# A change to a kernel

A Trainium2 kernel in raw Bass. Each change is traced through the code before it is run; then its result is given, and at the end why.

## The inputs

From the reference program:

~~~python
D_MODEL = 1024
BATCH = 1
SEQ = 256
DEPTH = 2
N_META = 16
Q_BLOCK = 128
ROPE_THETA = 500000.0
RMS_EPS = 1e-6
MLA_HEADS = 8
MLA_NOPE = 64
MLA_ROPE = 32
MLA_V = 64
MLA_Q_RANK = 384
MLA_KV_RANK = 256
DIFF_HEADS = 4
DIFF_DH = 64
DIFF_ROPE = DIFF_DH // 4
D_FF = -(-(8 * D_MODEL) // (3 * 256)) * 256
COL_Q_LAT = MLA_Q_RANK
COL_KV_LAT = MLA_KV_RANK
COL_K_ROPE = MLA_ROPE
COL_DIFF_Q = DIFF_HEADS * 2 * DIFF_DH
COL_DIFF_K = DIFF_HEADS * 2 * DIFF_DH
COL_DIFF_V = DIFF_HEADS * 2 * DIFF_DH
COL_GATE_A = D_MODEL
COL_GATE_B = D_MODEL
IN_COLS = COL_Q_LAT + COL_KV_LAT + COL_K_ROPE + COL_DIFF_Q + COL_DIFF_K + COL_DIFF_V + COL_GATE_A + COL_GATE_B
kernel_name = "hybrid_mla_diffattn_gated_block"
_drawn_inputs = setup_inputs
def setup_inputs(seed: int = 0) -> dict:
    key = jax.random.key(seed)
    ks = jax.random.split(key, 20)
    f32 = jnp.float32
    def w(k, shape, fan_in):
        return jax.random.normal(k, shape, f32) * (fan_in ** -0.5)
    def gain(k, shape):
        return 1.0 + 0.02 * jax.random.normal(k, shape, f32)
    return {
        "x": jax.random.normal(ks[0], (BATCH, SEQ, D_MODEL), f32),
        "meta_tokens": jax.random.normal(ks[1], (N_META, D_MODEL), f32),
        "norm_mix_pre": gain(ks[2], (DEPTH, D_MODEL)),
        "norm_mix_post": gain(ks[3], (DEPTH, D_MODEL)),
        "norm_ffn_pre": gain(ks[4], (DEPTH, D_MODEL)),
        "norm_ffn_post": gain(ks[5], (DEPTH, D_MODEL)),
        "w_in": w(ks[6], (DEPTH, D_MODEL, IN_COLS), D_MODEL),
        "mla_q_norm": gain(ks[7], (DEPTH, MLA_Q_RANK)),
        "mla_kv_norm": gain(ks[8], (DEPTH, MLA_KV_RANK)),
        "mla_w_uq": w(ks[9], (DEPTH, MLA_Q_RANK, MLA_HEADS * (MLA_NOPE + MLA_ROPE)), MLA_Q_RANK),
        "mla_w_ukv": w(ks[10], (DEPTH, MLA_KV_RANK, MLA_HEADS * (MLA_NOPE + MLA_V)), MLA_KV_RANK),
        "w_o_mla": w(ks[11], (DEPTH, MLA_HEADS * MLA_V, D_MODEL), MLA_HEADS * MLA_V),
        "diff_lambda": 0.1 * jax.random.normal(ks[12], (DEPTH, 4, DIFF_DH), f32),
        "diff_subln": gain(ks[13], (DEPTH, 2 * DIFF_DH)),
        "w_o_diff": w(ks[14], (DEPTH, DIFF_HEADS * 2 * DIFF_DH, D_MODEL), DIFF_HEADS * 2 * DIFF_DH),
        "w_out": w(ks[15], (DEPTH, D_MODEL, D_MODEL), D_MODEL),
        "w_gate_up": w(ks[16], (DEPTH, D_MODEL, 2 * D_FF), D_MODEL),
        "w_down": w(ks[17], (DEPTH, D_FF, D_MODEL), D_FF),
    }
def setup_inputs(seed=0):
    import zlib
    import numpy as np
    out = dict(_drawn_inputs(seed))
    spreads = {}
    factors = {'norm_ffn_post': 3.379,
     'mla_q_norm': 8.0,
     'mla_kv_norm': 7.302,
     'diff_lambda': 8.0,
     'diff_subln': 7.788}
    for name, (base, spread) in spreads.items():
        noise = np.random.default_rng([zlib.crc32(name.encode()), seed]).standard_normal(out[name].shape)
        drawn = base * np.exp(spread * noise) if base else spread * noise
        out[name] = __import__('jax').numpy.asarray(drawn.astype(out[name].dtype))
    for name, factor in factors.items():
        out[name] = (out[name] * factor).astype(out[name].dtype)
    return out
~~~

## The kernel

This version passes the check below. Parts that the changes do not touch are left out, as marked.

~~~python
import concourse.bass as bass
from concourse import mybir
from contextlib import ExitStack
import math
import numpy as np
P = 128
D_MODEL, SEQ, DEPTH, N_META = 1024, 256, 2, 16
TOK = SEQ + N_META
MLA_HEADS, NOPE, ROPE, MLA_V = 8, 64, 32, 64
Q_RANK, KV_RANK = 384, 256
DIFF_HEADS, DIFF_DH = 4, 64
DIFF_ROPE = DIFF_DH // 4
# ... lines 13 to 18 left out
KC = D_MODEL // P
QC, KVC = Q_RANK // P, KV_RANK // P
FC = D_FF // P
# ... lines 22 to 25 left out
SLOT = 8 * P
RING, RAW, AHEAD, BANKS = 8, 4, 6, 4
# ... lines 28 to 31 left out
B0, B1, A0, A1 = 0, 272, 272, 416
HEAD_SUMS = 448
E_COLS = A0 + 2 * P
T_A0, T_B0, T_A1, T_B1, T_B2 = 0, 128, 256, 272, 400
PT_COLS = 416
UNITS = DIFF_HEADS + MLA_HEADS
MAPS = 2 * DIFF_HEADS + MLA_HEADS
# ... lines 39 to 44 stand in the diff
    return u < DIFF_HEADS or (u - DIFF_HEADS) % 2 == 1
def token_chunks(t0):
    return [c for c in CH if c[0] >= t0]
NORMS = 7
PRE_MIX, NQ, NKV, NDIFF, POST_MIX, PRE_FFN, POST_FFN = range(NORMS)
PE_ADDS = {POST_MIX, POST_FFN, NORMS + POST_MIX, NORMS + POST_FFN}
LAST_NORM = NORMS * DEPTH - 1
CHUNKS = {PRE_MIX: KC, NQ: QC, NKV: KVC, POST_MIX: KC, PRE_FFN: KC, POST_FFN: KC}
ENDS = {"lat": [1] * 6, "dq": [1] * 4, "dk": [1] * 4, "dv": [1] * 4, "uq": [2, 2, 2], "ukv": [4, 4],
        "gate": [1] * 16, "oa": [2] * 4, "ob": [2] * 4, "out": [1] * 8, "gu": [1] * (2 * FC),
# ... lines 55 to 62 left out
GAIN_COLS = 80
FIRST = 4
X_PARTS = [(0, 1), (1, 2), (2, 4), (4, 6), (6, 8)]
X_OF = [0, 1, 2, 2, 3, 3, 4, 4]
PIECES = [(0, 1), (1, 2), (2, 3), (3, 4), (4, 6), (6, 8)]
# ... lines 68 to 74 left out
        self.slot, self.tile, self.name_of = {}, {}, []
# ... lines 76 to 91 left out
        self.emptied, counts = [], {}
# ... lines 93 to 96 left out
        self.bank, self.before = [], []
# ... lines 98 to 123 left out
def build_trunk(nc: bass.Bass, xT, x_rows, first_weights, weights, lam_in, consts, gain_rows, out):
    f32, f32r, bf16 = mybir.dt.float32, mybir.dt.float32r, mybir.dt.bfloat16
    ALU, ACT, AX = mybir.AluOpType, mybir.ActivationFunctionType, mybir.AxisListType
    plan = Plan()
    ctx = ExitStack()
    with ctx:
        base = -(-nc.sbuf_base // 32) * 32
        def place(at, tensors):
            made = []
            for name, shape, dt in tensors:
                size = int(np.prod(shape[1:])) * (2 if dt == bf16 else 4)
                made.append(nc.alloc_sbuf_tensor_at(name, shape, dt, offset=at))
                at += -(-size // 32) * 32
            return made, at
# ... lines 138 to 148 left out
        (head_rstd,), _ = place(base + 4 * ((RAW + 2 * RING) * SLOT + GAIN_COLS + 4 * KC * TOK + 6 * TOK), [("head_rstd", [P, DIFF_HEADS * TOK], f32)])
        (e_second,), _ = place(base + 4 * ((RAW + 2 * RING) * SLOT + GAIN_COLS + 4 * KC * TOK + 2 * TOK), [("e_second", [P, 2, A1], f32)])
# ... lines 151 to 153 left out
        lat_tmp_at = at - 4 * 3 * TOK
# ... lines 155 to 158 left out
        (q_t, dqk, v_tok, gates), at = place(att0, [
            ("q_t", [P, MLA_HEADS, TOK], f32), ("dqk_t", [P, 8, TOK], f32),
            ("v_tok", [P, 3, 1024], f32), ("gates", [P, 16, TOK], f32)])
        gates_last_at = at - 4 * TOK
        k_t = nc.alloc_sbuf_tensor_at("k_t", [P, MLA_HEADS, TOK], f32, offset=base + 4 * ((RAW + 2 * RING) * SLOT + GAIN_COLS + 3 * KC * TOK))
        lat_at = at
        (lat_hi, lat_lo), at = place(lat_at, [("lat_hi", [P, QC + KVC, TOK], f32r), ("lat_lo", [P, QC + KVC, TOK], f32r)])
        (e_t, pt, ptm), _ = place(lat_at, [("e_t", [P, 2, E_COLS], f32), ("pt", [P, 2, N_META + PT_COLS], f32), ("ptm", [P, UNITS, 16], f32)])
        assert _ <= at
        v_at = at
        (kv_t, dv_t), at = place(v_at, [("kv_t", [P, MLA_HEADS, TOK], f32), ("dv_t", [P, DIFF_HEADS, TOK], f32)])
        (am_hi, am_lo, od), _ = place(v_at, [("am_hi", [P, 4, TOK], f32r), ("am_lo", [P, 4, TOK], f32r),
# ... lines 171 to 176 stand in the diff
        q_rot = gates[:, 4:6, :]
        krope = dv_t[:, 0, :]
        (w_first,), _ = place(att0, [("w_first", [P, FIRST * SLOT], f32)])
        (x_tok, x_sq), _ = place(att0 + 4 * 16 * TOK, [("x_tok", [P, 3, D_MODEL], f32), ("x_sq", [P, 3, D_MODEL], f32)])
        dqk_at = att0 + 4 * MLA_HEADS * TOK
        (od_hi, od_lo), _ = place(dqk_at, [("od_hi", [P, 4, TOK], f32r), ("od_lo", [P, 4, TOK], f32r)])
        (ff_hi, ff_lo, gbuf, ubuf, sbuf_, pbuf), _ = place(att0, [
            ("ff_hi", [P, FC, TOK], f32r), ("ff_lo", [P, FC, TOK], f32r), ("gbuf", [P, 2, TOK], f32),
            ("ubuf", [P, 2, TOK], f32), ("sbuf", [P, 2, TOK], f32), ("pbuf", [P, 2, TOK], f32)])
        (gain_bc, r_tok), _ = place(_, [("gain_bc", [P, D_MODEL], f32), ("r_tok", [P, 2, D_MODEL], f32)])
        assert _ <= nc.sbuf_usable_end
        (o_tok, o_sq), _ = place(base + 4 * ((RAW + 2 * RING) * SLOT + GAIN_COLS + KC * TOK), [("o_tok", [P, 2, D_MODEL], f32), ("o_sq", [P, 2, D_MODEL], f32)])
# ... lines 189 to 217 left out
        ps = [ctx.enter_context(nc.psum_tensor(f"bank{i}", [P, 512], f32)) for i in range(8)]
        def sem(name):
            return ctx.enter_context(nc.semaphore(name))
        piece_in = [sem(f"piece_in{q}") for q in range(len(PIECES))]
        rows_in, row_squared = sem("rows_in"), sem("row_squared")
        piece_hi, piece_lo = sem("piece_hi"), sem("piece_lo")
        raw_in = [sem(f"raw_in{i}") for i in range(RAW)]
        x_in = [sem(f"x_in{q}") for q in range(5)]
        id_in, tables_in, mask_in, lam_loaded, out_done = (sem(n) for n in ("id_in", "tables_in", "mask_in", "lam_loaded", "out_done"))
        hi_ready, lo_ready = sem("hi_ready"), sem("lo_ready")
        pe_done, tile_free, act_free = sem("pe_done"), sem("tile_free"), sem("act_free")
        dve_step = sem("dve_step")
        warm_ready, const_ready, lam_ready, lam_exp = sem("warm_ready"), sem("const_ready"), sem("lam_ready"), sem("lam_exp")
        sq_ready, sq_added = sem("sq_ready"), sem("sq_added")
        norm_sum, norm_std, norm_rec, norm_bc, norm_ready = (sem(n) for n in ("norm_sum", "norm_std", "norm_rec", "norm_bc", "norm_ready"))
        r_ready, h_hi, h_lo = sem("r_ready"), sem("h_hi_ready"), sem("h_lo_ready")
        lat_ready_hi = sem("lat_hi_ready")
        rope_in, rope_done, kr_ready, kr_copied = sem("rope_in"), sem("rope_done"), sem("kr_ready"), sem("kr_copied")
        k_copied, q_placed = sem("k_copied"), sem("q_placed")
        v_ready, v_copied = sem("v_ready"), sem("v_copied")
        v_padded, probs_padded = sem("v_padded"), sem("probs_padded")
# ... lines 239 to 244 stand in the diff
        od_summed = sem("od_summed")
        od_squared, od_ready, od_hi_ready, od_lo_ready = sem("od_squared"), sem("od_ready"), sem("od_hi_ready"), sem("od_lo_ready")
        sig_ready, mix_ready, mix_hi, mix_lo = sem("sig_ready"), sem("mix_ready"), sem("mix_hi"), sem("mix_lo")
        gain_rows_in, r_turned, r_tok_ready = sem("gain_rows_in"), sem("r_turned"), sem("r_tok_ready")
        r_sent = sem("r_sent")
        o_done, o_summed, o_biased, o_rooted, o_scaled, o_inverse, o_ready = (
            sem(n) for n in ("o_done", "o_summed", "o_biased", "o_rooted", "o_scaled", "o_inverse", "o_ready"))
        silu_done, ff_prod, ff_hi_ready, ff_lo_ready = sem("silu_done"), sem("ff_prod"), sem("ff_hi_ready"), sem("ff_lo_ready")
# ... lines 253 to 255 left out
        def key_rotary_weights(n):
            raw = w_raw[:, n % RAW, 0:KC * ROPE].rearrange("p (k c) -> p k c", k=KC)
            return raw, w_hi[:, n % RING, 0:2 * KC * ROPE].rearrange("p (k c) -> p k c", k=KC)
        def bank_of(t):
            return plan.bank[t]
        def emptied(engine, t, more=0):
            by, count = plan.emptied[t]
            engine.wait_ge(act_free if by == "act" else tile_free, count + more)
        def head_blocks(l):
            return DIFF_HEADS * (TOK - T0(l)) // 32
        def maps_of(u):
# ... lines 267 to 272 stand in the diff
            return N_META if b >= 2 * DEPTH - 1 else 0
        @block.sync
        def _(sp):
            def load(n, width, i=None, per=0):
                m = n if i is None else n + per * i
                if n >= FIRST + RAW:
                    sp.wait_ge(lo_ready, m - RAW + 1)
                src = weights[bass.ds(m * P, P), 0:width] if i is not None else weights[m * P:(m + 1) * P, 0:width]
                sp.dma_start(w_raw[:, n % RAW, 0:width], src).then_inc(raw_in[n % RAW], 16)
            for i, (a, b) in enumerate(PIECES):
                if a in (0, 1, 2, 4, 6):
                    q = X_OF[a]
                    xs = slice(GAIN_COLS + a * TOK if a else 0, GAIN_COLS + X_PARTS[q][1] * TOK)
                    sp.dma_start(x_sb[:, xs], xT[:, xs]).then_inc(x_in[q], 16)
                if i >= 2:
                    ws = slice(FIRST * P * a, FIRST * P * b)
                    sp.dma_start(w_first[:, ws], first_weights[:, ws]).then_inc(piece_in[i], 16)
            load(4, SLOT)
            load(5, SLOT)
            load(6, SLOT)
            sp.dma_start(x_tok[:, 1:3, :], x_rows[:, D_MODEL:].rearrange("p (c d) -> p c d", c=2)).then_inc(rows_in, 16)
            sp.dma_start(x_tok[0:N_META, 0, :], x_rows[0:N_META, 0:D_MODEL]).then_inc(rows_in, 16)
            load(7, SLOT)
            sp.dma_start(cst[:, 0:P], consts[:, 0:P]).then_inc(id_in, 16)
            sp.dma_start(cst[:, P:], consts[:, 512:C_ALL]).then_inc(tables_in, 16)
            sp.dma_start(stage, consts[:, P:512 + P].rearrange("p (a b) -> p a b", a=2)[:, :, 0:256]).then_inc(mask_in, 16)
            sp.dma_start(lam_raw, lam_in).then_inc(lam_loaded, 16)
            first = FIRST + RAW
# ... lines 301 to 306 stand in the diff
                        load(first + j, SLOT, i, RING)
                for n in range(first + whole * RING, end):
                    load(n, SLOT)
                if l < DEPTH - 1:
                    with sp.Fori(0, KC // 2) as i:
                        for j in range(RING):
                            load(d0 + j, DOWN_SPLIT[j % 4] * P, i, RING)
                    first = d0 + 4 * KC
            sp.wait_ge(pe_done, plan.tile_done[plan.tile[DEPTH - 1, "out", KC - 1]])
            sp.dma_start(gain_bc[:, :], gain_rows).then_inc(gain_rows_in, 16)
            for c in range(2):
                for n in range(2):
                    cols = slice(n * HALF, (n + 1) * HALF)
                    sp.wait_ge(o_ready, 2 * c + n + 1)
                    sp.dma_start(out[c * P:(c + 1) * P, cols], o_tok[:, c, cols]).then_inc(out_done, 16)
            sp.wait_ge(out_done, 16 * 4)
        @block.scalar
        def _(act):
            def split(n, i=None, per=0):
# ... lines 326 to 328 left out
                act.wait_ge(raw_in[n % RAW], 16 * (n // RAW) + v)
                if n >= RING:
                    act.wait_ge(pe_done, plan.slot_done[n - RING] + u)
# ... lines 332 to 335 left out
                act.activation(w_hi[:, n % RING, :], w_raw[:, n % RAW, :], ACT.Copy).then_inc(hi_ready, 1)
# ... lines 337 to 347 left out
            def latent_root(K, bank, width, t0):
# ... lines 349 to 352 left out
                for c in range(n):
                    mm = act.activation(std[K % 2][:, c:c + 1], ps[bank][:, c:c + 1], ACT.Sqrt, bias=eps_h[:, c + 3 - n:c + 4 - n], scale=1.0 / width)
                mm.then_inc(norm_std, 1)
            def latent_eps(K):
                act.wait_ge(norm_std, K + 1)
                act.activation(eps_h, std[K % 2][:, 0:len(CH)], ACT.Square, scale=math.sqrt(EPS)).then_inc(eps_ready, 1)
            def latent(l, i):
                c0 = T0(l) if i < QC else 0
# ... lines 361 to 367 stand in the diff
            def root(K, bank, width, t0, heads=1, col=0):
                act.wait_ge(norm_sum, K)
                if K >= 2:
                    act.wait_ge(norm_rec, K - 1)
                n = heads * len(token_chunks(t0))
                act.activation(std[K % 2][:, 0:n], ps[bank][:, col:col + n], ACT.Sqrt, bias=eps, scale=1.0 / width).then_inc(norm_std, 1)
# ... lines 374 to 388 left out
            def piece_split(i):
                act.wait_ge(piece_in[i], 16)
                a, b = PIECES[i]
                ins = act.activation(w_hi[:, 0:FIRST, a * P:b * P], piece_of(w_first, a, b), ACT.Copy)
                if b == KC:
                    ins.then_inc(hi_ready, FIRST)
                else:
                    ins.then_inc(piece_hi, 1)
# ... lines 397 to 422 left out
            for l in range(DEPTH):
                t0, K0 = T0(l), NORMS * l
                S = lambda name, i=0: plan.slot[l, name, i]
                TL = lambda name, i=0: plan.tile[l, name, i]
# ... lines 427 to 442 left out
                act.activation(k_t[64:96, :, :], krope[64:96, None, :].to_broadcast([32, MLA_HEADS, TOK]), ACT.Copy).then_inc(kr_ready, 1)
                for n in range(S("dq") + 4, S("dk") + 4):
                    split(n + HI_AHEAD)
                for st, i in TURNS:
# ... lines 447 to 453 left out
                    if st == "ukv":
                        for h in range(4 * i, 4 * i + 4):
                            emptied(act, TL("ukv", h))
                            act.activation(k_t[0:64, h, :], kv_t[0:64, h, :], ACT.Copy).then_inc(k_copied, 1)
                def v_evac(g):
# ... lines 459 to 461 left out
                    for c, (a, b) in enumerate(KEYS):
                        n = b - a
                        if g == 0:
                            act.activation(v_tok[0:n, c, 0:512], ps[4 + c][0:n, :], ACT.Copy).then_inc(v_copied, 1)
# ... lines 466 to 471 stand in the diff
                            scale = DIFF_SCALE if u < DIFF_HEADS else pscale[:, part:part + 1]
                            last = act.activation(e[:, a:b], ps[bank][:, a:b], ACT.Exp, bias=mx[u % 2][:, s + part:s + part + 1],
                                                  scale=scale, accum_out=sm[u % 2][:, s + part:s + part + 1])
                        last.then_inc(exp_ready, 1)
                def hi_out(u):
                    if not ends_product(u):
                        return
                    act.wait_ge(pv_ready, PRODUCTS * l + products_to(u))
                    if u < DIFF_HEADS:
                        act.activation(od[:, u, t0:], ps[7][:, t0:TOK], ACT.Copy).then_inc(out_copied, 1)
# ... lines 482 to 488 stand in the diff
                    u = i - 4
                    if u < 0:
                        split(S("gate") + i + HI_AHEAD)
# ... lines 492 to 500 left out
                        elif l == 0:
                            act.wait_ge(meta_shift, 1)
                            act.activation(pm[:, 1, 0:128], pm[:, 0, 0:128], ACT.Exp, scale=pscale[0:16, 2:3])
                            act.activation(pm[:, 1, 128:256], pm[:, 0, 128:256], ACT.Exp, scale=DIFF_SCALE).then_inc(meta_exp, 1)
                        continue
# ... lines 506 to 513 stand in the diff
                        act.wait_ge(probs_padded, 1)
                        act.activation(ptm[0:16, :, :], ps[7][0:16, 256:256 + 16 * UNITS].rearrange("p (a b) -> p a b", a=UNITS), ACT.Copy).then_inc(meta_copied, 1)
                    if u == UNITS - 1:
                        act.activation(idle_act, eps, ACT.Sqrt)
                    if u == 5:
# ... lines 519 to 524 stand in the diff
                act.activation(head_std[:, 0:n], ps[6][:, HEAD_SUMS:HEAD_SUMS + n], ACT.Sqrt, bias=eps, scale=1.0 / (2 * DIFF_DH)).then_inc(norm_std, 1)
                hi_out(UNITS - 1)
                for q in range(4):
                    emptied(act, TL("gate") + 4 * q + 3)
# ... lines 529 to 531 left out
                for i in range(2, 4):
                    split(S("oa") + i + HI_AHEAD)
                    for d in range(2 * i - 4, 2 * i - 2):
                        act.wait_ge(od_ready, DIFF_HEADS * l + d + 1)
# ... lines 536 to 596 left out
            for k in range(FC):
# ... lines 598 to 601 left out
                elif 6 <= k < 14:
                    b = k - 6
                    act.wait_ge(r_sent, 16 * 4)
                    rows = r_tok[32 * (b % 4):32 * (b % 4) + 32, b // 4, :].rearrange("p (m j) -> p m j", j=32)
                    act.dma_start(rows, tokens[b]).then_inc(r_tok_ready, 16)
# ... lines 607 to 616 left out
        def _(pool):
# ... lines 618 to 638 left out
            for l in range(DEPTH):
# ... lines 640 to 647 left out
                pool.memset(v_tok[:, 2, :], 0.0).then_inc(v_padded, 1)
                pool.wait_ge(v_padded, l + 1)
                rope_add(l, 1, dqk[:, 0:4, t0:], rot["dq"][:, :, t0:])
                pool.wait_ge(pe_done, plan.tile_done[plan.tile[l, "ukv", MLA_HEADS - 1]])
                rope_add(l, 2, dqk[:, 4:8, :], rot["dk"])
                rope_add(l, 3, q_rot[:, :, t0:], rot["uq"][:, :, t0:])
                pool.wait_ge(rope_done, 4 * (l + 1))
                if l == 0:
                    pool.memset(ptm[:, :, :], 0.0)
# ... lines 657 to 666 stand in the diff
                    pool.tensor_tensor(od[:, d, t0:], head_rstd[:, d * w:(d + 1) * w], od[:, d, t0:], ALU.mult).then_inc(od_ready, 1)
                for m in range(KC):
                    emptied(pool, plan.tile[l, "ob", m])
                    pool.tensor_tensor(gates[:, 8 + m, t0:], gates[:, 8 + m, t0:], gates[:, m, t0:], ALU.add).then_inc(mix_ready, 1)
                sum_squares(K0 + POST_MIX, t0)
                sum_squares(K0 + PRE_FFN, t0)
                def product(j, i=None):
                    o = 0 if i is None else RING * i
# ... lines 675 to 680 left out
                    pool.tensor_tensor(pbuf[:, j % 2, t0:], sbuf_[:, j % 2, t0:], ubuf[:, j % 2, t0:], ALU.mult).then_inc(ff_prod, 1)
# ... lines 682 to 690 left out
        def _(dve):
            steps = [0]
            def step(ins):
                steps[0] += 1
                ins.then_inc(dve_step, 1)
                return steps[0]
            def after(v):
                dve.wait_ge(dve_step, v)
# ... lines 699 to 718 left out
            def evac(t, dst, factor, rows=slice(0, P), t0=0):
                dve.wait_ge(pe_done, plan.tile_done[t])
                dve.tensor_tensor(dst, ps[bank_of(t)][rows, t0:TOK], factor, ALU.mult).then_inc(tile_free, 1)
            def lo_part(b, c, g, l, t0):
                dve.wait_ge(h_hi, KC * b + c + 1)
                dve.scalar_tensor_tensor(out=hl[:, c, t0:], in0=r[:, c, t0:], scalar=gain[:, l, g + c:g + c + 1],
                                         in1=hh[:, c, t0:].bitcast(f32), op0=ALU.mult, op1=ALU.subtract).then_inc(h_lo, 1)
            def residual(b, K, gp, lp, t0):
                parts, made = (tres, rstd_q), {}
                def product(c):
                    if c >= 2:
                        dve.wait_ge(r_ready, KC * (b - 1) + c - 1)
                    ins = dve.scalar_tensor_tensor(out=parts[c % 2][:, t0:], in0=y[:, c, t0:], scalar=gain[:, lp, gp + c:gp + c + 1],
# ... lines 732 to 758 left out
            def piece_split(i):
# ... lines 760 to 764 left out
                ins = dve.tensor_tensor(w_lo[:, 0:FIRST, a * P:b * P], piece_of(w_first, a, b), w_hi[:, 0:FIRST, a * P:b * P].bitcast(f32), ALU.subtract)
# ... lines 766 to 795 left out
                emptied(dve, plan.tile[0, "ukv", MLA_HEADS - 1])
# ... lines 797 to 809 left out
            for l in range(DEPTH):
                t0, K0 = T0(l), NORMS * l
                S = lambda name, i=0: plan.slot[l, name, i]
                TL = lambda name, i=0: plan.tile[l, name, i]
# ... lines 814 to 841 left out
                def query_scales(K, n):
                    dve.wait_ge(norm_rec, K + 1)
                    col = rec[K % 2]
# ... lines 845 to 896 left out
                def gate(i):
                    evac(TL("gate") + i, gates[:, i, t0:], rstd_h[:, t0:], t0=t0)
                def negmax(u):
                    U = UNITS * l + u
                    if U >= 2:
                        dve.wait_ge(probs_ready, U - 1)
                    for m, (bank, _, s) in enumerate(maps_of(u)):
                        dve.wait_ge(scores_ready, MAPS * l + first_map(u) + m + 1)
                        dve.reduce_max(mx[u % 2][:, s:s + 1], ps[bank][:, B0:B1], AX.X)
                        v = step(dve.reduce_max(mx[u % 2][:, s + 1:s + 2], ps[bank][:, A0:A1], AX.X))
                        after(v)
                        if u < DIFF_HEADS:
                            dve.tensor_scalar(mx[u % 2][:, s:s + 2], mx[u % 2][:, s:s + 2], -DIFF_SCALE, None, ALU.mult).then_inc(negmax_ready, 1)
                        else:
                            dve.tensor_tensor(mx[u % 2][:, s:s + 2], mx[u % 2][:, s:s + 2], nscale, ALU.mult).then_inc(negmax_ready, 1)
                def probs(u):
                    M = MAPS * l + first_map(u)
                    s = sm[u % 2]
                    e = maps_of(u)[0][1]
# ... lines 916 to 925 stand in the diff
                    v = step(dve.reciprocal(s[:, 2:4], s[:, 2:4]))
                    after(v)
                    v = step(dve.tensor_scalar(s[:, 2:4], s[:, 2:4], neglam[:, l:l + 1], None, ALU.mult))
                    after(v)
                    for part, (a, b), done in ((1, (A0, A1), probs_first), (0, (B0, B1), probs_ready)):
                        dve.scalar_tensor_tensor(out=e[:, a:b], in0=e_second[:, u % 2, a:b], scalar=s[:, 2 + part:3 + part],
                                                 in1=e[:, a:b], op0=ALU.mult, op1=ALU.add).then_inc(done, 1)
                def out_part(u):
                    if u >= DIFF_HEADS and ends_product(u):
                        k = (u - DIFF_HEADS) // 2
                        dve.wait_ge(out_hi, MLA_HEADS // 2 * l + k + 1)
                        dve.tensor_tensor(am_lo[:, k, t0:], ps[7][:, t0:TOK], am_hi[:, k, t0:].bitcast(f32),
                                          ALU.subtract).then_inc(out_copied, 1)
                for i in range(16):
                    u = i - 4
                    if u < 0:
# ... lines 942 to 946 left out
                        if i == 3 and l == 0:
# ... lines 948 to 959 left out
                            after(v)
                            v = step(dve.tensor_tensor(m3(pm[:, 2, :]), m3(pm[:, 1, :]), mxm[:, :, None].to_broadcast([16, 16, 16]), ALU.mult))
                            after(v)
# ... lines 963 to 965 left out
                        gate(i)
                        continue
                    if u:
# ... lines 969 to 976 stand in the diff
                        dve.wait_ge(od_squared, l + 1)
                        dve.tensor_reduce(head_part[:, 0:n], od_sq[:, 0:32 * n].rearrange("p (b j) -> p b j", j=32), AX.X, ALU.add, apply_transpose=True).then_inc(od_summed, 1)
                K = K0 + NDIFF
                n = head_blocks(l)
                dve.wait_ge(norm_std, K + 1)
# ... lines 982 to 987 stand in the diff
                        dve.wait_ge(sig_ready, 4 * l + m // 4 + 1)
                    evac(TL("oa") + m, gates[:, m, t0:], gates[:, m, t0:], t0=t0)
                    if m in (4, 5):
                        for d in (2 * m - 8, 2 * m - 7):
                            dve.wait_ge(od_hi_ready, DIFF_HEADS * l + d + 1)
                            dve.scalar_tensor_tensor(out=od_lo[:, d, t0:], in0=od[:, d, t0:], scalar=gsub[:, l:l + 1],
                                                     in1=od_hi[:, d, t0:].bitcast(f32), op0=ALU.mult, op1=ALU.subtract).then_inc(od_lo_ready, 1)
# ... lines 995 to 1026 left out
                def pair(j, i=None, first=False):
# ... lines 1028 to 1033 left out
                    for k, buf in ((0, gbuf), (1, ubuf)):
# ... lines 1035 to 1037 left out
                        dve.tensor_tensor(buf[:, j % 2, t0:], ps[bank_of(t + k + (0 if i is None else RING))][:, t0:TOK], rstd_h[:, t0:], ALU.mult).then_inc(tile_free, 1)
# ... lines 1039 to 1042 left out
                    if l == DEPTH - 1 and i is None and j >= 2:
                        for c in (2 * j - 4, 2 * j - 3):
                            dve.transpose(turned[:, c::KC, :], r[:, c, N_META:].rearrange("p (b i) -> p b i", i=32)).then_inc(r_turned, 1)
# ... lines 1046 to 1086 left out
        def _(pe):
# ... lines 1088 to 1100 left out
            def tile(t, n, at, width, src, t0, i=None, per=0, inside=None):
                bank_free(t, i, per)
                for k, (a, b) in enumerate(src):
                    if inside and k in inside:
                        inside[k]()
                    mm = block(t, n, at + k * width, width, a, b, t0, k == 0, k == len(src) - 1, ahead=0 if i is None else per)
                mm.then_inc(pe_done, 1)
            def first_tiles(tiles, ready):
# ... lines 1109 to 1111 left out
                hi_sem, lo_sem, base = ready
                def low(k):
                    pe.wait_ge(lo_sem, base + k + 1)
                    for t, n, src, t0 in tiles:
                        mm = pe.matmul(ps[bank_of(t)][:, t0:TOK], w_hi[:, n % RING, k * P:(k + 1) * P], src[k][1],
# ... lines 1117 to 1128 left out
            def start_tiles(src):
                for i, (a, b) in enumerate(PIECES):
# ... lines 1131 to 1146 left out
                    for k in range(a, b):
                        for t in range(FIRST):
                            mm = pe.matmul(ps[t][:, :TOK], w_lo[:, t, k * P:(k + 1) * P], src[k][0], start=False, stop=k == KC - 1)
                            if k == KC - 1:
                                mm.then_inc(pe_done, 1)
            def key_rotary_tile(t, n, src):
                bank_free(t)
                pe.matmul(ps[bank_of(t)][0:2 * ROPE, 0:TOK], w_hi[:, n % RING, 0:2 * ROPE], src[0][0], start=True, stop=False)
                for k, (x_hi, x_lo) in enumerate(src):
                    at = 2 * ROPE * k
                    pe.matmul(ps[bank_of(t)][0:ROPE, 0:TOK], w_hi[:, n % RING, at:at + ROPE], x_lo, start=False, stop=False)
                    if k:
                        mm = pe.matmul(ps[bank_of(t)][0:2 * ROPE, 0:TOK], w_hi[:, n % RING, at:at + 2 * ROPE], x_hi, start=False, stop=k == KC - 1)
                mm.then_inc(pe_done, 1)
            def first_spread():
                pe.wait_ge(id_in, 16)
                pe.wait_ge(norm_rec, 1)
                for c, (a, _) in enumerate(CH):
                    mm = pe.transpose(ps[7][:, 64 + a:64 + a + P], rec[0][:, c:c + 1].to_broadcast([P, P]), ident)
                mm.then_inc(norm_bc, 1)
            def sums(a, bank, col, srcs, count=True, last_ready=None):
                chunks = token_chunks(a)
                for s, src in enumerate(srcs):
                    if s:
                        last_ready()
                    for c, (t_a, _) in enumerate(chunks):
                        last = s == len(srcs) - 1 and c == len(chunks) - 1
                        mm = pe.matmul(ps[bank][:, col + c:col + c + 1], src[:, t_a:t_a + P], ones, start=s == 0 and c == 0, stop=last)
# ... lines 1175 to 1184 left out
            def spread(K, bank, t0, col=0, count=True):
                for c, (a, _) in enumerate(token_chunks(t0)):
                    mm = pe.transpose(ps[bank][:, 64 + a:64 + a + P], rec[K % 2][:, col + c:col + c + 1].to_broadcast([P, P]), ident)
# ... lines 1188 to 1202 left out
            for l in range(DEPTH):
                t0, K0 = T0(l), NORMS * l
                S = lambda name, i=0: plan.slot[l, name, i]
                TL = lambda name, i=0: plan.tile[l, name, i]
# ... lines 1207 to 1245 left out
                            tile(TL("ukv", h), n, (h % 4) * KVC * P, P, kvsrc, 0)
                def v_transposes(g):
# ... lines 1248 to 1255 left out
                    for c, (a, b) in enumerate(KEYS):
                        for s in range(4):
                            if g == 0:
                                mm = pe.transpose(ps[4 + c][0:b - a, s * P:(s + 1) * P], dv_t[:, s, a:b], ident)
                            else:
                                mm = pe.transpose(ps[4 + c][0:b - a, s * MLA_V:(s + 1) * MLA_V], kv_t[NOPE:, 4 * (g - 1) + s, a:b], ident[NOPE:, NOPE:])
                    mm.then_inc(v_ready, 1)
# ... lines 1263 to 1267 left out
                def keys_ready():
# ... lines 1269 to 1271 left out
                    pe.wait_ge(k_copied, MLA_HEADS * (l + 1))
                def meta_rows():
# ... lines 1274 to 1276 left out
                    for m, (q, k) in enumerate(maps):
                        mm = pe.matmul(ps[7][0:16, 16 * m:16 * m + 16], q, k[:, 0:16], start=False, stop=m == 15)
                        if m == 11:
                            mm.then_inc(meta_half, 1)
                            pe.wait_ge(meta_half, 1)
                    mm.then_inc(meta_scores, 1)
                def meta_transposes():
                    pe.wait_ge(meta_probs, 1)
                    for u in range(UNITS):
                        m = 8 + u if u < DIFF_HEADS else u - DIFF_HEADS
                        mm = pe.matmul(ps[7][0:16, 256 + 16 * u:272 + 16 * u], pm[:, 2, 16 * m:16 * m + 16], ident[0:16, 0:16],
                                       start=True, stop=True)
                    mm.then_inc(meta_pt, 1)
# ... lines 1290 to 1308 left out
                def transposes(u):
                    if u < DIFF_HEADS:
                        pe.wait_ge(probs_first, DIFF_HEADS * l + u + 1)
                    else:
                        pe.wait_ge(probs_ready, UNITS * l + u + 1)
                    if u == 0:
                        pe.wait_ge(probs_padded, l + 1)
                    e = maps_of(u)[0][1]
                    for end, src in ((T_A1 + 16, A0 + P), (T_A0 + P, A0), (T_B2 + 16, B0 + 2 * P), (T_B0 + P, B0), (T_B1 + P, B0 + P)):
                        if u < DIFF_HEADS and end == T_B2 + 16:
                            pe.wait_ge(probs_ready, UNITS * l + u + 1)
# ... lines 1320 to 1328 stand in the diff
                        pe.wait_ge(meta_placed, u + 1)
                    if u < DIFF_HEADS:
                        parts = [(u, 0, P, P * u)]
                    else:
                        col = P * (DIFF_HEADS + (u - DIFF_HEADS) // 2)
# ... lines 1334 to 1344 stand in the diff
                    inside = None
                    if u == -1:
                        inside = {4: first_scores}
                    elif u == 0 and l == 0:
                        inside = {2: meta_transposes}
                    slot_ready(S("gate") + i)
                    tile(TL("gate") + i, S("gate") + i, 0, P, late, t0, inside=inside)
# ... lines 1352 to 1362 stand in the diff
                            keys_ready()
                            if l == 0:
                                pe.wait_ge(const_ready, 2)
                                meta_rows()
                def first_output_tiles(src):
                    def chunk(m, k):
                        mm = block(TL("oa") + m, S("oa") + m // 2, (m % 2 * 4 + k) * P, P, *src[k], t0, k == 0, k == 3)
                        if k == 3:
                            mm.then_inc(pe_done, 1)
                    def heads_ready(k):
                        pe.wait_ge(out_copied, PRODUCTS * l + DIFF_HEADS + k + 1)
# ... lines 1374 to 1388 left out
                def two_half_tiles(st, src, chunk_ready):
# ... lines 1390 to 1392 left out
                    for k in range(4):
                        chunk_ready(k)
                        for m in range(2):
                            mm = block(TL(st) + m, S(st), (m * 4 + k) * P, P, *src[k], t0, k == 0, k == 3)
                            if k == 3:
                                mm.then_inc(pe_done, 1)
# ... lines 1399 to 1405 left out
                two_half_tiles("ob", src, lambda k: pe.wait_ge(od_lo_ready, DIFF_HEADS * l + k + 1))
# ... lines 1407 to 1427 left out
                for m in range(KC):
# ... lines 1429 to 1431 left out
                    for j, cnt in enumerate(DOWN_SPLIT):
                        n = d0 + 4 * m + j
                        slot_ready(n)
                        for q in range(cnt):
                            if m == 0:
                                pe.wait_ge(ff_lo_ready, FC * l + k + 1)
                            mm = block(t, n, q * P, P, ff_hi[:, k, t0:], ff_lo[:, k, t0:], t0, k == 0, k == FC - 1)
# ... lines 1439 to 1442 left out
            def part(k, c, n):
                at, n0 = N_META + P * c, (d0 + k) % RING
# ... lines 1445 to 1453 left out
            for k in range(FC - TAIL):
                slot_ready(d0 + k)
                pe.wait_ge(ff_lo_ready, FC * (DEPTH - 1) + k + 1)
                for c in range(2):
                    for n in range(2):
                        mm = part(k, c, n)
                mm.then_inc(pe_done, 1)
            for k in range(FC - TAIL, FC):
                slot_ready(d0 + k)
                pe.wait_ge(ff_lo_ready, FC * (DEPTH - 1) + k + 1)
                for n in range(2):
                    mm = part(k, 0, n)
                    if k == FC - 1:
                        mm.then_inc(o_done, 1)
            for n in range(2):
                for k in range(FC - TAIL, FC):
                    mm = part(k, 1, n)
# ... lines 1471 to 1492 left out
def pack_weights(w_in, w_uq, w_ukv, w_oa, w_ob, w_out, w_gu, w_down):
    plan = Plan()
# ... lines 1495 to 1498 left out
    def put(n, parts):
        at = 0
# ... lines 1501 to 1503 left out
    for l in range(DEPTH):
        S = lambda name, i=0: plan.slot[l, name, i]
# ... lines 1506 to 1515 left out
        for h in range(MLA_HEADS):
            at = (h % 4) * KVC * P
# ... lines 1518 to 1538 left out
def kernel(x, meta_tokens, norm_mix_pre, norm_mix_post, norm_ffn_pre, norm_ffn_post, w_in, mla_q_norm,
# ... lines 1540 to 1556 left out
    first = packed[0:FIRST * P].reshape(FIRST, P, SLOT)
    first = np.concatenate([first[:, :, a * P:b * P].transpose(1, 0, 2).reshape(P, -1) for a, b in PIECES], axis=1)
# ... lines 1559 to 1562 left out
    ins = [nc.dram_tensor(k, v.shape, f32, kind="ExternalInput").ap() for k, v in arrays.items()]
# ... lines 1564 to 1567 left out
~~~

## The check

Each version is built for the chip and then run in the instruction-level simulator with its race detector on. The run must end, and the outputs must be finite and agree with the reference within bounds. A version can fail by a data race, a semaphore race, a deadlock, NaN or inf, wrong values, a read of memory that it has not written, or a refusal by the build. The simulator fills memory that was never written with NaN and refuses most reads of bytes that still belong to an earlier tile. The race detector takes semaphore waits and drains, with what follows from them, as order. Queue order serves between TensorE's matmuls and transposes, except in the row-tile case below; on another engine it does not order a compute instruction's write after an earlier compute instruction's read, whatever the distance. It also counts as data races, when nothing orders them, two engines on one PSUM bank and 32-partition quadrant, reads included; two matmuls from different row tiles of one tiling mode into one bank and quadrant; and two Pool instructions in which different Q7 cores both read or both write the same 16 partitions, the cores being counted from each operand's start partition. A wait on an engine's compute instruction covers its earlier compute instructions. Most reads of SBUF or PSUM bytes last written under another tensor's name are refused, padding included.

## Change 1, to the kernel above

~~~diff
--- before.py
+++ after.py
@@ -39,6 +39,12 @@
 PRODUCTS = DIFF_HEADS + MLA_HEADS // 2
 def first_map(u):
     return 2 * u if u < DIFF_HEADS else u + DIFF_HEADS
+MOVED = range(DIFF_HEADS, UNITS - 2)
+MOVES = 4
+def moved_to(l, u):
+    return len(MOVED) * l + u - MOVED[0] + 1
+def turned_to(l, u):
+    return (UNITS - len(MOVED)) * l + (u if u < MOVED[0] else u - len(MOVED)) + 1
 def products_to(u):
     return u + 1 if u < DIFF_HEADS else DIFF_HEADS + (u - DIFF_HEADS) // 2 + 1
 def ends_product(u):
@@ -171,6 +177,11 @@
                                              ("od", [P, DIFF_HEADS, TOK], f32)])
         assert _ <= at
         (b_t,), at = place(at, [("b_t", [P, 4, TOK], f32)])
+        (pt_a,), _ = place(base + 4 * ((RAW + 2 * RING) * SLOT + GAIN_COLS + 4 * KC * TOK + 6 * TOK), [("pt_a", [P, 2, N_META + PT_COLS], f32)])
+        (pt_b0,), _ = place(lat_at + 4 * (2 * E_COLS + 2 * (N_META + PT_COLS) + 16 * UNITS), [("pt_b0", [P, N_META + PT_COLS], f32)])
+        assert _ <= lat_at + 4 * 10 * TOK
+        (pt_b1,), _ = place(lat_tmp_at + 4 * TOK, [("pt_b1", [P, N_META + PT_COLS], f32)])
+        moved = nc.dram_tensor("moved", (DEPTH * len(MOVED) * A1, P), f32).ap()
         (pm,), _ = place(lat_tmp_at, [("pm", [16, 3, 256], f32)])
         (maskmb,), _ = place(gates_last_at, [("maskmb", [16, 256], bf16)])
         rot = {"dq": b_t, "dk": gates[:, 8:12, :], "uq": gates[:, 6:8, :]}
@@ -239,6 +250,7 @@
         meta_half, meta_scores, meta_shift, meta_exp = (sem(n) for n in ("meta_half", "meta_scores", "meta_shift", "meta_exp"))
         meta_probs, meta_pt, meta_copied, meta_placed = sem("meta_probs"), sem("meta_pt"), sem("meta_copied"), sem("meta_placed")
         probs_first = sem("probs_first")
+        probs_turned, probs_sent, probs_landed, edges_padded = sem("probs_turned"), sem("probs_sent"), sem("probs_landed"), sem("edges_padded")
         scores_ready, negmax_ready, exp_ready, probs_ready = (sem(n) for n in ("scores_ready", "negmax_ready", "exp_ready", "probs_ready"))
         pt_ready, pt_copied, pv_ready, out_hi, out_copied = (sem(n) for n in ("pt_ready", "pt_copied", "pv_ready", "out_hi", "out_copied"))
         eps_ready = sem("eps_ready")
@@ -267,6 +279,12 @@
             if u < DIFF_HEADS:
                 return [(4, e_t[:, u % 2, :], 0), (5, e_second[:, u % 2, :], 2)]
             return [(4 + u % 2, e_t[:, u % 2, :], 0)]
+        def probs_of(u):
+            if u not in MOVED:
+                return pt[:, u % 2, :]
+            return pt_a[:, u % 2, :] if (u - MOVED[0]) // 2 % 2 == 0 else (pt_b0, pt_b1)[u % 2][:, :]
+        def moved_rows(l, u):
+            return moved[(moved_to(l, u) - 1) * A1:moved_to(l, u) * A1, :]
         def T0(l):
             return 0 if l < DEPTH - 1 else N_META
         def boundary_from(b):
@@ -301,6 +319,34 @@
             for l in range(DEPTH):
                 d0 = plan.slot[l, "down", 0]
                 end = d0 if l < DEPTH - 1 else plan.slots
+                def send_probs(u):
+                    sp.wait_ge(probs_turned, moved_to(l, u))
+                    to = moved_rows(l, u).rearrange("(b k) q -> k b q", k=32)
+                    for g in range(4):
+                        sp.dma_start(to[:, :, 32 * g:32 * g + 32], e_second[32 * g:32 * g + 32, u % 2, :].rearrange("p (b q) -> p b q", q=32)).then_inc(probs_sent, 16)
+                def fetch_probs(u):
+                    if u == MOVED[0]:
+                        sp.wait_ge(edges_padded, l + 1)
+                    if u >= MOVED[0] + 4:
+                        sp.wait_ge(pv_ready, PRODUCTS * l + products_to(u - 4))
+                    sp.wait_ge(probs_sent, 16 * MOVES * moved_to(l, u))
+                    p, rows = probs_of(u), moved_rows(l, u)
+                    sp.dma_start(p[:, N_META + T_B0:].rearrange("p (c q) -> p c q", c=2)[:, :, 0:P], rows[B0:B0 + 2 * P, :].rearrange("(c k) q -> k c q", c=2)).then_inc(probs_landed, 16)
+                    sp.dma_start(p[:, N_META + T_A0:N_META + T_A0 + P], rows[A0:A0 + P, :]).then_inc(probs_landed, 16)
+                    for at, row in ((T_A1, A0 + P), (T_B2, B0 + 2 * P)):
+                        sp.dma_start(p[0:16, N_META + at:N_META + at + 16], rows[row:row + 16, P - 16:]).then_inc(probs_landed, 16)
+                at = plan.slot[l, "gate", 14] + MOVED[0]
+                whole = (at - first) // RING
+                with sp.Fori(0, whole) as i:
+                    for j in range(RING):
+                        load(first + j, SLOT, i, RING)
+                for n in range(first + whole * RING, at):
+                    load(n, SLOT)
+                for u in MOVED:
+                    load(at + u - MOVED[0], SLOT)
+                    send_probs(u)
+                    fetch_probs(u)
+                first = at + len(MOVED)
                 whole = (end - first) // RING
                 with sp.Fori(0, whole) as i:
                     for j in range(RING):
@@ -361,7 +407,8 @@
                 t, K = plan.tile[l, "lat", i], NORMS * l + (NQ if i < QC else NKV)
                 act.wait_ge(pe_done, plan.tile_done[t])
                 if l and i == 0:
-                    act.wait_ge(pt_ready, UNITS * l)
+                    act.wait_ge(pt_ready, turned_to(0, UNITS - 1))
+                    act.wait_ge(probs_landed, 16 * MOVES * moved_to(0, MOVED[-1]))
                 square(K, i if i < QC else i - QC, ps[bank_of(t)][:, c0:TOK], c0)
                 act.activation(lat_hi[:, i, c0:], ps[bank_of(t)][:, c0:TOK], ACT.Copy,
                                scale=gain[:, l, G_Q + i:G_Q + i + 1]).then_inc(lat_ready_hi, 1)
@@ -466,6 +513,8 @@
                         else:
                             act.activation(v_tok[0:n, c, 512 + 256 * (g - 1):768 + 256 * (g - 1)], ps[4 + c][0:n, 0:256], ACT.Copy).then_inc(v_copied, 1)
                 def exps(u):
+                    if u - 2 in MOVED:
+                        act.wait_ge(probs_turned, moved_to(l, u - 2))
                     for m, (bank, e, s) in enumerate(maps_of(u)):
                         act.wait_ge(negmax_ready, MAPS * l + first_map(u) + m + 1)
                         for part, (a, b) in enumerate(((B0, B1), (A0, A1))):
@@ -482,7 +531,9 @@
                         return
                     act.activation(am_hi[:, (u - DIFF_HEADS) // 2, t0:], ps[7][:, t0:TOK], ACT.Copy).then_inc(out_hi, 1)
                 def pt_evac(u):
-                    act.wait_ge(pt_ready, UNITS * l + u + 1)
+                    if u in MOVED:
+                        return
+                    act.wait_ge(pt_ready, turned_to(l, u))
                     b = u % 2
                     act.activation(pt[:, b, N_META:], ps[6][:, 0:PT_COLS], ACT.Copy).then_inc(pt_copied, 1)
                 for i in range(16):
@@ -506,8 +557,10 @@
                     exps(u)
                     if u >= 1:
                         pt_evac(u - 1)
-                    if u >= 2:
+                    if 2 <= u < DIFF_HEADS + 2:
                         hi_out(u - 2)
+                    elif u - 3 in MOVED:
+                        hi_out(u - 3)
                     split(S("gate") + i + HI_AHEAD)
                     if u == 0 and l == 0:
                         act.wait_ge(meta_pt, 1)
@@ -519,6 +572,7 @@
                         act.wait_ge(out_copied, PRODUCTS * l + DIFF_HEADS)
                         w = TOK - t0
                         act.activation(od_sq[:, 0:DIFF_HEADS * w].rearrange("p (a b) -> p a b", a=DIFF_HEADS), od[:, :, t0:], ACT.Square).then_inc(od_squared, 1)
+                hi_out(MOVED[-1])
                 pt_evac(UNITS - 1)
                 act.wait_ge(norm_sum, K0 + NDIFF)
                 n = head_blocks(l)
@@ -657,10 +711,18 @@
                 pool.memset(e_t[:, :, A1:E_COLS], 0.0).then_inc(probs_padded, 1)
                 if l == 0:
                     pool.wait_ge(meta_copied, 1)
+                else:
+                    emptied(pool, plan.tile[l, "ukv", MLA_HEADS - 1])
+                for p in (probs_of(MOVED[0]), probs_of(MOVED[1]), pt_b0, pt_b1):
+                    ins = pool.memset(p[:, N_META + T_A1:].rearrange("p (c q) -> p c q", q=16)[:, ::(T_B2 - T_A1) // 16, :], 0.0)
+                ins.then_inc(edges_padded, 1)
+                if l == 0:
                     for u in range(UNITS):
-                        if u >= 2:
-                            pool.wait_ge(pv_ready, products_to(u - 2))
-                        pool.tensor_copy(pt[:, u % 2, 0:N_META], ptm[:, u, :]).then_inc(meta_placed, 1)
+                        if u - (2 if u not in MOVED else 4) in (0, 1, 4, 5):
+                            pool.wait_ge(pv_ready, products_to(u - (2 if u not in MOVED else 4)))
+                        if u >= UNITS - 2:
+                            pool.wait_ge(pv_ready, DIFF_HEADS)
+                        pool.tensor_copy(probs_of(u)[:, 0:N_META], ptm[:, u, :]).then_inc(meta_placed, 1)
                 pool.wait_ge(norm_bc, K0 + NDIFF + 1)
                 for d in range(DIFF_HEADS):
                     w = TOK - t0
@@ -916,10 +978,16 @@
                     dve.wait_ge(exp_ready, M + 1)
                     v = step(dve.reciprocal(s[:, 0:2], s[:, 0:2]))
                     after(v)
-                    step(dve.tensor_scalar(e[:, B0:B1], e[:, B0:B1], s[:, 0:1], None, ALU.mult))
+                    v = step(dve.tensor_scalar(e[:, B0:B1], e[:, B0:B1], s[:, 0:1], None, ALU.mult))
                     ins = dve.tensor_scalar(e[:, A0:A1], e[:, A0:A1], s[:, 1:2], None, ALU.mult)
                     if u >= DIFF_HEADS:
                         ins.then_inc(probs_ready, 1)
+                        if u in MOVED:
+                            after(v)
+                            dve.wait_ge(probs_ready, UNITS * l + u + 1)
+                            if u - 2 in MOVED:
+                                dve.wait_ge(probs_sent, 16 * MOVES * moved_to(l, u - 2))
+                            dve.transpose(e_second[:, u % 2, :], e[:, 0:A1]).then_inc(probs_turned, 1)
                         return
                     step(ins)
                     dve.wait_ge(exp_ready, M + 2)
@@ -969,8 +1037,8 @@
                         negmax(u)
                     split(S("gate") + i + AHEAD)
                     probs(u)
-                    if u >= 2:
-                        out_part(u - 2)
+                    if u - 3 in MOVED:
+                        out_part(u - 3)
                     gate(i)
                     if u == 6:
                         n = head_blocks(l)
@@ -982,6 +1050,7 @@
                 dve.reciprocal(head_rec[:, 0:n], head_std[:, 0:n]).then_inc(norm_rec, 1)
                 dve.wait_ge(norm_rec, K + 1)
                 dve.transpose(head_rstd[:, 0:32 * n].rearrange("p (b j) -> p b j", j=32), head_rec[:, 0:n, None].to_broadcast([P, n, 32])).then_inc(norm_bc, 1)
+                out_part(MOVED[-1])
                 out_part(UNITS - 1)
                 for m in range(KC):
                     if m % 4 == 0:
@@ -1320,9 +1389,10 @@
                         mm = pe.transpose(ps[6][:, end - P:end], e[:, src:src + P], ident)
                     mm.then_inc(pt_ready, 1)
                 def pv(u):
-                    pe.wait_ge(pt_copied, UNITS * l + u + 1)
-                    if not ends_product(u):
-                        return
+                    if u in MOVED:
+                        pe.wait_ge(probs_landed, 16 * MOVES * moved_to(l, u))
+                    else:
+                        pe.wait_ge(pt_copied, turned_to(l, u))
                     if l or u:
                         pe.wait_ge(out_copied, PRODUCTS * l + products_to(u) - 1)
                     if l == 0:
@@ -1334,11 +1404,11 @@
                         parts = [(u - 1, 0, MLA_V, col), (u, MLA_V, P, col + MLA_V)]
                     first_at = 0 if l == 0 else N_META
                     for unit, a, b, col in parts:
-                        pe.matmul(ps[7][a:b, first_at:TOK], v_tok[:, 0, col:col + b - a], pt[:, unit % 2, first_at:N_META + T_A1], start=True, stop=False)
+                        pe.matmul(ps[7][a:b, first_at:TOK], v_tok[:, 0, col:col + b - a], probs_of(unit)[:, first_at:N_META + T_A1], start=True, stop=False)
                     for unit, a, b, col in parts:
-                        pe.matmul(ps[7][a:b, 128:TOK], v_tok[:, 1, col:col + b - a], pt[:, unit % 2, N_META + T_A1:N_META + T_B2], start=False, stop=False)
+                        pe.matmul(ps[7][a:b, 128:TOK], v_tok[:, 1, col:col + b - a], probs_of(unit)[:, N_META + T_A1:N_META + T_B2], start=False, stop=False)
                     for unit, a, b, col in parts:
-                        mm = pe.matmul(ps[7][a:b, 256:TOK], v_tok[:, 2, col:col + b - a], pt[:, unit % 2, N_META + T_B2:], start=False, stop=True)
+                        mm = pe.matmul(ps[7][a:b, 256:TOK], v_tok[:, 2, col:col + b - a], probs_of(unit)[:, N_META + T_B2:], start=False, stop=True)
                     mm.then_inc(pv_ready, 1)
                 for i in range(16):
                     u = i - 4
@@ -1352,11 +1422,14 @@
                     if u >= 0:
                         if u < UNITS - 1:
                             scores(u + 1)
-                        if u:
+                        if 0 < u <= DIFF_HEADS:
                             pv(u - 1)
+                        elif u - 2 in MOVED and ends_product(u - 2):
+                            pv(u - 2)
                         if u == UNITS - 2:
                             head_sums()
-                        transposes(u)
+                        if u not in MOVED:
+                            transposes(u)
                     elif i < 3:
                         v_transposes(i)
                         if i == 2:
~~~

### Trace

1. The hunks, in order.
   - Constants: `MOVED` = units 4..9, `MOVES` = 4, counters `moved_to` (6 per layer) and `turned_to` (6 per layer).
   - Buffers: `pt_a` (over `head_rstd`), `pt_b0` (over the latent area), `pt_b1` (over `pm`), DRAM `moved`.
   - Semaphores: `probs_turned`, `probs_sent`, `probs_landed`, `edges_padded`.
   - Helpers `probs_of`, `moved_rows`.
   - SP: `send_probs`, `fetch_probs`, loads split around them.
   - ACT: waits in `latent` and `exps`, `pt_evac` skips moved units, `hi_out` at lag 3, `hi_out(9)` after the loop.
   - Pool: edge memsets, new waits around the meta copies.
   - DVE: block transpose into `e_second`, `out_part` at lag 3, `out_part(9)` after the loop.
   - PE: `pv` waits on `probs_landed` or `pt_copied`, runs at lag 2; `transposes` skips moved units.

2. Is the layout right? The DVE transpose works in 32×32 blocks, so `e_second[32g+k, 32b+q]` = `e[32g+q, 32b+k]`. The send puts that at `moved[32b+k, 32g+q]`, which is key row, query column. The fetch from `p[:, N_META + T_B0:]` spans columns 144..431, two groups of 144, keeping 144..271 (T_B0) and 288..415 (T_B1 = 272, plus 16). T_A0 lands at 16..143. The edges land at 272..287 and 416..431 from rows 400..415 and 256..271, queries 112..127. Everything agrees with the old PSUM layout.

3. Are edge rows 16..127 written? The memset views columns 272..431 as ten groups of 16 with step (400-256)//16 = 9, so groups 0 and 9, on all partitions, for both halves of `pt_a` and for `pt_b0` and `pt_b1`. Units 8 and 9 reuse the same halves, and the DMAs never touch those rows. `sp.wait_ge(edges_padded, l + 1)` puts the first fetch after the zeros.

4. Overlaps. `e_second` ends at 2·272+832 = 1376 floats, below `pt_a` at 1632. `pt_b0` runs 2112..2544, inside 2720. `pt_b1` shares bytes with `pm`, but Pool passes `meta_copied`, which follows the PE read of `pm`. `pt_a` against the later `head_rstd` write: ACT's `hi_out(9)` waits for that product before `norm_std` is raised, and DVE waits on `norm_std`. The other lines around `lat_tmp_at` are left out.

5. Meta copies, l = 0. Units 2, 3 wait for products 1, 2; units 4, 5 likewise; 6 and 7 wait for nothing (fresh buffers); 8 and 9 wait for product 5, the last read of `pt_a`; 10 and 11 wait for product 4, the last read of `pt`. Product 5 needs `meta_placed` 6, which comes before, so there is no cycle.

6. DVE transpose. `e` part B is covered by `after(v)`, part A by the `probs_ready` wait. Overwriting `e_second[u%2]`: for units 4 and 5 the earlier reads are DVE's own in units 2 and 3, and the `probs_ready` wait covers earlier DVE instructions; for 6..9 the DMA read is covered by `probs_sent` of u-2. ACT's rewrite of `e_t` waits on `probs_turned` of u-2. Each of these has a line.

7. Do SP's waits stall the weight loads into a cycle? Load for u=6 is slot gate0+20 and wants the DVE split of gate0+16, made at DVE iteration u=6 before `probs(6)`. `fetch_probs(8)` wants product 5, made by PE at u=7. PE needs nothing that SP loads after that before u=7. No cycle shows in the printed lines.

8. Is `probs_sent` unambiguous? Four sends raise it by 64. SP itself waits for 64·`moved_to` in `fetch_probs` before it issues the next unit's sends. So no increment of a later unit can stand in, and DVE's wait for u-2 is sound too.

9. Is `probs_landed` treated the same way? A fetch has one T_B DMA, one T_A DMA and two edge DMAs, again 64. PE waits `16 * MOVES * moved_to(l, u)`: at u=7 it runs `pv(5)` and waits for 128, meaning units 4 and 5. Nothing in SP waits on `probs_landed`. After issuing fetch 5, SP goes to `load`, `send_probs(6)` and `fetch_probs(6)`. Fetch 6 waits only for `probs_sent` ≥ 192; the `pv_ready` test starts at u ≥ 8.

10. Does another chain hold fetch 6 back until PE has passed 128? Scores 6 are issued by PE at u=5. ACT `exps(6)` and DVE `probs(6)` depend on `negmax`, `probs_turned` of unit 4 and `probs_sent` of unit 4. DVE's and ACT's outputs of product 5 come at their iteration u=8. None of these needs fetch 5 landed. So fetches 5 and 6 (and 7) can be in flight together, before PE's wait at u=7. For 4, 5, 6: with unit 4 giving 64 and unit 5 only part of its 64, increments of unit 6 can bring the count to 128.

11. Could the shared SP queue order them? The Trainium skill (DMA: Bandwidth & Descriptors) states that completion is not FIFO per issuing engine, and that two DMAs in flight on one semaphore let a wait pass before the earlier one has landed; it asks for one semaphore per in-flight slot. HWDGE also posts the unused engines' part of the 16 at once: the edge DMA has 16 partitions, but the rule holds for any split. So the wait for 128 can be met by different increments. `pv(7)` waiting for 256 has the same defect with fetch 8, which is released by product 5, not 6. `pv(9)` at 384 is a layer total and is sound; so is the `latent` wait.

12. A removed wait. The old `pv(10)` waited for `pt_copied` and returned; it stood between `transposes(10)` and `transposes(11)`. Now PE at u=11 runs `pv(9)`, which waits on `probs_landed` and `out_copied`, then `transposes(11)` writes `ps[6]`. ACT reads `ps[6]` for unit 10 in `pt_evac(10)` after `exps(11)`. `probs_ready` of unit 11 follows `exps(11)`, not the copy. A link could come only through DVE's split of gate0+21 before `probs(11)`, if ACT's split of that slot is made after `pt_evac(10)`. That needs `HI_AHEAD` = 6; its value is left out. With a larger value, this is a data race on bank 6.

13. Lag changes elsewhere. `pv(7)` at u=9 waits for `out_copied` 5; `out_part(5)` is at DVE u=8, after ACT `hi_out(5)` at u=8, after product 5 at PE u=7. `pv(11)` waits `turned_to` = 6 copies per layer (units 0..3, 10, 11). The counts agree.

14. Weighing. The layout, the padding and most reuse are closed. Step 11's defect lies in the order itself, in layer 0 at unit 7, and is met before step 12's, which is at unit 11 and rests on an unseen constant. The version is expected to be stopped by a semaphore race on `probs_landed`; a data race is the second possibility.

Verdict before the run: it fails with a semaphore race (chance of passing: 14 in 100).

### Result

The version failed with a data race.

~~~text
PsumBankConflict: PSUM bank conflict (core 0): PE WRITE(bank6) and the earlier Activation READ(bank6) both use PSUM bank 6, partitions 0-31, and nothing orders them: the earlier instruction is Activation instruction #157 and engine PE is only synchronized with Activation instructions through #156.
Prior Instruction I-1102 : ACT Activation wait:S[pt_ready]>=5 out=[dt.float32@pt_80_set+16:[[864, 128], [1, 416]]] in=[dt.float32@bank6_set:[[512, 128], [1, 416]], 0, 1, 0] func=ActivationFunctionType.Copy  update:S[pt_copied]++1
Current Instruction I-5797 :  PE Matmult wait:S[probs_ready]>=12 out=[dt.float32@bank6_set+144:[[512, 128], [1, 128]]] in=[dt.float32@cst_64_set:[[1344, 128], [1, 128]], dt.float32@e_t_79_set+928:[[1056, 128], [1, 128]]] start_tensor_calc=True stop_tensor_calc=True is_transpose=True tile_size=(128, 128) tile_position=(0, 0) 
~~~

## Trying a fix

Step 12 found it: activation #157 is `pt_evac(10)` (`pt_ready` >= 5), and the matmul waiting on `probs_ready` >= 12 is `transposes(11)`, in bank 6. `transposes` must await the previous copy. Separately, step 11's `probs_landed` race remains; the SP wait mends it.

~~~diff
--- before.py
+++ after.py
@@ -330,4 +330,6 @@
                     if u >= MOVED[0] + 4:
                         sp.wait_ge(pv_ready, PRODUCTS * l + products_to(u - 4))
+                    if moved_to(l, u) > 1:
+                        sp.wait_ge(probs_landed, 16 * MOVES * (moved_to(l, u) - 1))
                     sp.wait_ge(probs_sent, 16 * MOVES * moved_to(l, u))
                     p, rows = probs_of(u), moved_rows(l, u)
@@ -1383,4 +1385,6 @@
                     if u == 0:
                         pe.wait_ge(probs_padded, l + 1)
+                    if l or u:
+                        pe.wait_ge(pt_copied, turned_to(l, u) - 1)
                     e = maps_of(u)[0][1]
                     for end, src in ((T_A1 + 16, A0 + P), (T_A0 + P, A0), (T_B2 + 16, B0 + 2 * P), (T_B0 + P, B0), (T_B1 + P, B0 + P)):
~~~

For unit 11 the PE wait asks for five copies, so `pt_evac(10)` precedes the write; that copy needs `exps(11)`, whose scores PE issued at unit 10, so no cycle appears. Each fetch now starts after the previous 64 increments, which SP's own earlier DMAs supply. The remaining risk is a hidden fault later, in layer 1 or in regions whose left-out lines reuse `e_second` or `pt_b1`. Chance of passing: 77 in 100.

The patched version passed the check.

The run confirms the PE wait on `pt_copied`, though not on a chip. It cures the fault; only unit 11 needs it. It does not show that the SP wait was needed: full `probs_sent` already covered the previous fetch, so "step 11's `probs_landed` race remains" is wrong and that hunk only repeats an order that was there. "Each fetch" also excepts layer 0's unit 4, which the guard skips.

## Why change 1 failed

The deciding rule, in the check and in the Trainium skill's PSUM page, is that two engines on one bank and quadrant need an order, reads included. Before the change, `pv(10)` supplied it by waiting before its early return; for units 1 to 3 and 10 a `pv` call still does, and for layer 1's unit 0 it is `pv(11)`, whose call is among the left-out lines. On a chip the overlap would raise `PSUM_COLLISION`, or the copy could take unit 11's data; how often is not run.

The trace in hindsight. Step 12 had the cause. Step 14 ranked it second because it took step 11 as certain, so its forecast of a semaphore race is false too.

Step 11's conclusion is false, and so is step 10's that fetches 5 and 6 can be in flight together; both missed what closes it. SP issues fetch 5, then the four sends of unit 6, then waits `sp.wait_ge(probs_sent, 16 * MOVES * moved_to(l, u))` before fetch 6. Each send has 32 as its slowest dimension on both sides, so it uses 16 engines. The Trainium skill's DMA page says an engine's semaphore write lands only after every earlier write from that engine, across its queues. Full `probs_sent` therefore means fetch 5 has landed before fetch 6 is issued, and fetch 6's increments come after those that the wait for 128 counts. The same holds for fetches 7 and 8.

Step 12's possible link through `HI_AHEAD` is refuted by the message; nothing ordered the pair.

To carry over. When a change moves or skips a call that waits before returning early, list that wait and find what still orders the accesses that it held apart. Before calling a shared DMA semaphore racy, check whether, before the next DMA on that semaphore is issued, a full wait on a later DMA of the same queue already covers the earlier one, where, as here, both use 16 engines and the earlier one adds 16.
